# Latents phase: the last ones-matmul, square root and scaling of each RMS norm are deferred until after the next projection's matmuls

A Trainium2 kernel in raw Bass for eight cores, reviewed for correctness before it was run.

## The reference

~~~python
import jax, jax.numpy as jnp
from jax import lax
import numpy as np
D_MODEL = 2048
BATCH = 8
SEQ = 2048
DEPTH = 1
GM_WIDTH = 2048
CHUNK = 128
GM_GROUPS = 16
GM_GROUP_DIM = GM_WIDTH // GM_GROUPS
MLA_HEADS = 16
Q_LORA = 512
KV_LORA = 256
QK_NOPE = 128
QK_ROPE = 64
V_HEAD = 128
ROPE_THETA = 10000.0
Q_BLOCK = 128
D_FF = 5632
CONV_W = 3
EPS = 1e-6
N_MOD = 6
IN_SIZES = (GM_WIDTH, GM_WIDTH, Q_LORA, KV_LORA, QK_ROPE, D_MODEL, D_MODEL)
IN_COLS = sum(IN_SIZES)
IN_SPLITS = tuple(int(s) for s in np.cumsum(IN_SIZES)[:-1])
kernel_name = "hybrid_gmlp_mla_convffn_block"
def rmsnorm(x, g):
    xf = x.astype(jnp.float32)
    y = xf * lax.rsqrt(jnp.mean(xf * xf, axis=-1, keepdims=True) + EPS)
    return (y * g.astype(jnp.float32)).astype(x.dtype)
def layernorm(x, g, b):
    xf = x.astype(jnp.float32)
    mu = jnp.mean(xf, axis=-1, keepdims=True)
    var = jnp.mean(jnp.square(xf - mu), axis=-1, keepdims=True)
    y = (xf - mu) * lax.rsqrt(var + EPS)
    return (y * g.astype(jnp.float32) + b.astype(jnp.float32)).astype(x.dtype)
def rope_tables(positions, dtype):
    inv = ROPE_THETA ** (-jnp.arange(0, QK_ROPE, 2, dtype=jnp.float32) / QK_ROPE)
    ang = positions.astype(jnp.float32)[..., None] * inv
    return jnp.cos(ang).astype(dtype), jnp.sin(ang).astype(dtype)
def apply_rope(x, cos, sin):
    x1, x2 = jnp.split(x, 2, axis=-1)
    return jnp.concatenate([x1 * cos - x2 * sin, x2 * cos + x1 * sin], axis=-1)
def gmlp_spatial_gating(u, v, ln_g, ln_b, w_s, b_s):
    B, S, _ = v.shape
    v = layernorm(v, ln_g, ln_b)
    v = v.reshape(B, S // CHUNK, CHUNK, GM_GROUPS, GM_GROUP_DIM)
    mask = jnp.tril(jnp.ones((CHUNK, CHUNK), dtype=w_s.dtype))
    mixed = jnp.einsum('bnpgd,gqp->bnqgd', v, w_s * mask) + b_s.T[None, None, :, :, None]
    return u * mixed.reshape(B, S, GM_WIDTH)
def mla_attention(q_lat, kv_lat, k_pe, positions, q_norm_g, w_uq, kv_norm_g, w_ukv):
    B, S, _ = q_lat.shape
    q = (rmsnorm(q_lat, q_norm_g) @ w_uq).reshape(B, S, MLA_HEADS, QK_NOPE + QK_ROPE)
    kv = (rmsnorm(kv_lat, kv_norm_g) @ w_ukv).reshape(B, S, MLA_HEADS, QK_NOPE + V_HEAD)
    q_nope, q_pe = q[..., :QK_NOPE], q[..., QK_NOPE:]
    k_nope, v = kv[..., :QK_NOPE], kv[..., QK_NOPE:]
    cos, sin = rope_tables(positions, q.dtype)
    q_pe = apply_rope(q_pe, cos[:, :, None], sin[:, :, None])
    k_pe = apply_rope(k_pe, cos, sin)
    q = jnp.concatenate([q_nope, q_pe], axis=-1)
    k = jnp.concatenate([k_nope, jnp.broadcast_to(k_pe[:, :, None], (B, S, MLA_HEADS, QK_ROPE))], axis=-1)
    scale = (QK_NOPE + QK_ROPE) ** -0.5
    n_blocks = S // Q_BLOCK
    q_blocks = q.reshape(B, n_blocks, Q_BLOCK, MLA_HEADS, QK_NOPE + QK_ROPE).transpose(1, 0, 2, 3, 4)
    key_pos = jnp.arange(S)
    def attend(args):
        qb, i = args
        s = jnp.einsum('bqhd,bkhd->bhqk', qb, k).astype(jnp.float32) * scale
        q_pos = i * Q_BLOCK + jnp.arange(Q_BLOCK)
        causal = key_pos[None, :] <= q_pos[:, None]
        s = jnp.where(causal[None, None], s, -1e30)
        p = jax.nn.softmax(s, axis=-1).astype(v.dtype)
        return jnp.einsum('bhqk,bkhd->bqhd', p, v)
    o = lax.map(attend, (q_blocks, jnp.arange(n_blocks)))
    return o.transpose(1, 0, 2, 3, 4).reshape(B, S, MLA_HEADS * V_HEAD)
def causal_dwconv(h, w, b):
    S = h.shape[1]
    hp = jnp.pad(h, ((0, 0), (CONV_W - 1, 0), (0, 0)))
    return sum(w[k] * hp[:, k:k + S] for k in range(CONV_W)) + b
def setup_inputs(seed: int = 0) -> dict:
    key = jax.random.key(seed)
    ks = jax.random.split(key, 32)
    f32 = jnp.float32
    nrm = lambda k, shape, s: jax.random.normal(k, shape, f32) * s
    gain = lambda k, n: 1.0 + 0.02 * jax.random.normal(k, (n,), f32)
    offset = jax.random.randint(ks[2], (BATCH, 1), 0, 4096, dtype=jnp.int32)
    positions = (jnp.arange(SEQ, dtype=jnp.int32)[None, :] + offset).astype(jnp.int32)
    return {
        "x": nrm(ks[0], (BATCH, SEQ, D_MODEL), 1.0),
        "c": nrm(ks[1], (BATCH, D_MODEL), 1.0),
        "positions": positions,
        "w_ada": nrm(ks[3], (D_MODEL, N_MOD * D_MODEL), 0.5 * D_MODEL ** -0.5),
        "b_ada": nrm(ks[4], (N_MOD * D_MODEL,), 0.01),
        "pre_norm1_g": gain(ks[5], D_MODEL),
        "w_in": nrm(ks[6], (D_MODEL, IN_COLS), D_MODEL ** -0.5),
        "gm_ln_g": gain(ks[7], GM_WIDTH),
        "gm_ln_b": nrm(ks[8], (GM_WIDTH,), 0.01),
        "gm_w_s": nrm(ks[9], (GM_GROUPS, CHUNK, CHUNK), CHUNK ** -0.5),
        "gm_b_s": 1.0 + 0.02 * jax.random.normal(ks[10], (GM_GROUPS, CHUNK), f32),
        "w_branch_a": nrm(ks[11], (GM_WIDTH, D_MODEL), GM_WIDTH ** -0.5),
        "q_norm_g": gain(ks[12], Q_LORA),
        "w_uq": nrm(ks[13], (Q_LORA, MLA_HEADS * (QK_NOPE + QK_ROPE)), Q_LORA ** -0.5),
        "kv_norm_g": gain(ks[14], KV_LORA),
        "w_ukv": nrm(ks[15], (KV_LORA, MLA_HEADS * (QK_NOPE + V_HEAD)), KV_LORA ** -0.5),
        "w_branch_b": nrm(ks[16], (MLA_HEADS * V_HEAD, D_MODEL), (MLA_HEADS * V_HEAD) ** -0.5),
        "w_out": nrm(ks[17], (D_MODEL, D_MODEL), D_MODEL ** -0.5),
        "post_norm1_g": gain(ks[18], D_MODEL),
        "pre_norm2_g": gain(ks[19], D_MODEL),
        "w_up": nrm(ks[20], (D_MODEL, 2 * D_FF), D_MODEL ** -0.5),
        "conv_w": nrm(ks[21], (CONV_W, 2 * D_FF), CONV_W ** -0.5),
        "conv_b": nrm(ks[22], (2 * D_FF,), 0.01),
        "w_down": nrm(ks[23], (D_FF, D_MODEL), D_FF ** -0.5),
        "post_norm2_g": gain(ks[24], D_MODEL),
    }
def reference(x, c, positions, w_ada, b_ada, pre_norm1_g, w_in, gm_ln_g, gm_ln_b, gm_w_s, gm_b_s,
              w_branch_a, q_norm_g, w_uq, kv_norm_g, w_ukv, w_branch_b, w_out, post_norm1_g,
              pre_norm2_g, w_up, conv_w, conv_b, w_down, post_norm2_g):
    B = x.shape[0]
    mod = (jax.nn.silu(c) @ w_ada + b_ada).reshape(B, N_MOD, D_MODEL)
    shift1, scale1, gate1 = mod[:, None, 0], mod[:, None, 1], mod[:, None, 2]
    shift2, scale2, gate2 = mod[:, None, 3], mod[:, None, 4], mod[:, None, 5]
    for _ in range(DEPTH):
        h = rmsnorm(x, pre_norm1_g) * (1.0 + scale1) + shift1
        z = h @ w_in
        u, v, q_lat, kv_lat, k_pe, g_a, g_b = jnp.split(z, IN_SPLITS, axis=-1)
        y_a = gmlp_spatial_gating(jax.nn.gelu(u), jax.nn.gelu(v), gm_ln_g, gm_ln_b, gm_w_s, gm_b_s) @ w_branch_a
        y_b = mla_attention(q_lat, kv_lat, k_pe, positions, q_norm_g, w_uq, kv_norm_g, w_ukv) @ w_branch_b
        merged = jax.nn.sigmoid(g_a) * y_a + jax.nn.sigmoid(g_b) * y_b
        x = x + gate1 * rmsnorm(merged @ w_out, post_norm1_g)
        h = rmsnorm(x, pre_norm2_g) * (1.0 + scale2) + shift2
        up = causal_dwconv(h @ w_up, conv_w, conv_b)
        gate_h, val_h = jnp.split(up, 2, axis=-1)
        ffn = (jax.nn.silu(gate_h) * val_h) @ w_down
        x = x + gate2 * rmsnorm(ffn, post_norm2_g)
    return x
~~~

## The kernel before

This version passed the check below.

Parts that the change does not touch are left out, as marked.

~~~python
import numpy as np
import concourse.bass as bass
import concourse.mybir as mybir
from concourse.bass_utils import run_bass_kernel_spmd
F32 = mybir.dt.float32
BF16 = mybir.dt.bfloat16
I32 = mybir.dt.int32
AF = mybir.ActivationFunctionType
ALU = mybir.AluOpType
AX = mybir.AxisListType
SIZE = {F32: 4, I32: 4, BF16: 2}
D = 2048
S = 2048
KC = D // 128
NB = 2
NT = S // NB
NTT = NT // 128
EPS = 1e-6
D_FF = 5632
FC = D_FF // 128
DOWN_ROWS = [*range(33, 44), *range(0, 16), *range(27, 33), *range(16, 27)]
C_BADA, C_G1, C_G2, C_GP1, C_GP2, C_LNG, C_LNB, C_QG, C_KVG, C_C, C_CW, C_CB = (
    0, 96, 112, 128, 144, 160, 176, 192, 196, 198, 214, 478)
C_INV, C_SGN, C_NPI, C_NPS = 566, 567, 568, 569
NCOL = 570
# ... lines 26 to 30 left out
class Prog:
    ENG = ("pe", "act", "dve", "pool", "sp")
    def __init__(self, nc):
        self.nc = nc
        self.ops = {e: [] for e in self.ENG}
        self.sems = {e: nc.alloc_semaphore("s_" + e) for e in self.ENG}
# ... lines 37 to 43 left out
    def dsem(self, name):
        if name not in self.dsems:
            s = self.nc.alloc_semaphore("d_" + name)
# ... lines 47 to 50 left out
    def where(self, a):
# ... lines 52 to 72 left out
        run = 1
        while dims and dims[-1][0] == run:
            run *= dims.pop()[1]
        for s, c in dims:
            offs = (offs[:, None] + s * np.arange(c)[None, :]).ravel()
# ... lines 78 to 82 left out
    def _deps(self, eng, reads, writes):
# ... lines 84 to 102 left out
        if eng == "pe":
            need.pop(own, None)
        w = self.waited[eng]
        waits = []
        for s, v in need.items():
            if w.get(s, 0) < v:
                waits.append((s, v))
                w[s] = v
        return waits
# ... lines 112 to 123 left out
    def op(self, eng, fn, reads=(), writes=()):
        waits = self._deps(eng, reads, writes)
        self.cnt[eng] += 1
        sem = self.sems[eng].num
        self.ops[eng].append((waits, fn, (sem, 1)))
        self._mark(sem, self.cnt[eng], reads, writes)
    def dma(self, eng, name, fn, reads=(), writes=()):
# ... lines 131 to 133 left out
        if w.get(sem, 0) < self.dcnt[sem]:
            waits.append((sem, self.dcnt[sem]))
            w[sem] = self.dcnt[sem]
        self.dcnt[sem] += 16
        self.ops[eng].append((waits, fn, (sem, 16)))
        self._mark(sem, self.dcnt[sem], reads, writes)
    def wait_stores(self, eng, names):
        waits = [(self.dsem(n), self.dcnt[self.dsem(n)]) for n in names]
        self.ops[eng].append((waits, None, None))
    def emit(self):
        nc, ops, semobj = self.nc, self.ops, self.semobj
# ... lines 145 to 169 left out
class WPool:
    def __init__(self, P, nc, nslots, elems):
        self.P = P
        self.slots = [nc.alloc_sbuf_tensor("wslot%d" % i, [128, elems], BF16) for i in range(nslots)]
# ... lines 174 to 177 left out
    def declare(self, tag, src, kc, ncols):
        self.plan.append((tag, src, kc, ncols))
    def _issue(self, i):
        tag, src, kc, ncols = self.plan[i]
        s = i % len(self.slots)
        dst = self.slots[s][:, 0:kc * ncols].rearrange("p (k o) -> p k o", k=kc)
        self.P.dma("pool", "w%d" % s, lambda e, dst=dst, src=src: e.dma_start(out=dst, in_=src), writes=[dst])
    def next(self, tag):
        i = self.cur
        assert self.plan[i][0] == tag, (self.plan[i][0], tag)
        while self.issued < min(len(self.plan), i + 1 + len(self.slots) - self.live):
            self._issue(self.issued)
            self.issued += 1
# ... lines 191 to 194 left out
O_U, O_V, O_QL, O_KVL, O_KPE, O_GA, O_GB = 0, 2048, 4096, 4608, 4864, 4928, 6976
SCALE = float(192 ** -0.5)
PI = float(np.pi)
def build():
    nc = bass.Bass("TRN2", target_bir_lowering=False)
    P = Prog(nc)
    dt = lambda name, shape, ty, kind: nc.dram_tensor(name, shape, ty, kind=kind).ap()
# ... lines 202 to 217 left out
    gg_d = nc.dram_tensor("gg_scr", [2, D], F32).ap()
    k_d = nc.dram_tensor("k_scr", [16, 128, NT], BF16).ap()
    v_d = nc.dram_tensor("v_scr", [16, 128, 8 * 129], BF16).ap()
    wm_d = nc.dram_tensor("wm_scr", [128, 2048], BF16).ap()
    cg_d = nc.dram_tensor("cg_scr", [128, 2048], F32).ap()
    h1_d = nc.dram_tensor("h1_scr", [NTT, 128, KC * 128], BF16).ap()
    sb = lambda name, shape, ty: nc.alloc_sbuf_tensor("sb_" + name, shape, ty)
# ... lines 225 to 230 left out
    stat = sb("stat", [128, 256], F32)
    epsc = sb("epsc", [128, 1], F32)
    onef = sb("onef", [128, 1], F32)
    scf = sb("scf", [128, KC], F32)
# ... lines 235 to 242 left out
    ps = [nc.alloc_psum_tensor("ps%d" % i, [128, 512], F32) for i in range(8)]
# ... lines 244 to 268 left out
    KV = ((scr[:, 4096:6144], scr[:, 6144:8208].rearrange("p (k d) -> p k d", k=16)),
# ... lines 270 to 274 left out
    for z in (big[:, 8192:15360], scr[:, 0:7168]):
        upb.append(([[z[:, 1056 * (2 * i + k) + 28:1056 * (2 * i + k + 1)].bitcast(F32) for k in range(2)] for i in range(2)],
                    [z[:, 4224 + 1024 * i:5248 + 1024 * i].bitcast(F32) for i in range(2)], z[:, 6272:6784]))
    y2a = mrg[:, :, :].rearrange("p k t -> p (k t)").bitcast(F32).rearrange("p (q n o) -> p q n o", q=2, n=8)
# ... lines 279 to 312 left out
    def act(out, in_, func, reads=(), writes=(), **kw):
        extra = [kw[k] for k in ("scale", "bias") if k in kw and not isinstance(kw[k], float)]
        acc = [kw["accum_out"]] if "accum_out" in kw else []
        P.op("act", lambda e: e.activation(out=out, in_=in_, func=func, **kw),
             reads=[in_] + extra + list(reads), writes=[out] + acc + list(writes))
    def tt(out, in0, in1, op, eng="dve"):
        P.op(eng, lambda e: e.tensor_tensor(out=out, in0=in0, in1=in1, op=op), reads=[in0, in1], writes=[out])
    def ts(out, in0, s1, s2, op0, op1=None, eng="dve"):
# ... lines 321 to 328 left out
    def copy(out, in_, eng="dve"):
        P.op(eng, lambda e: e.tensor_copy(out=out, in_=in_), reads=[in_], writes=[out])
    def recip(out, in_):
        P.op("dve", lambda e: e.reciprocal(out=out, in_=in_), reads=[in_], writes=[out])
    def wsrc(w_d, j):
        return w_d[j].rearrange("p (k o) -> p k o", o=512)
    def consts(plan):
        if plan:
            return
        P.op("pool", lambda e: e.memset(epsc[:, :], EPS), writes=[epsc[:, :]])
        P.op("pool", lambda e: e.memset(ones[:, :], 1.0), writes=[ones[:, :]])
        P.dma("sp", "cols", lambda e: e.dma_start(out=cols[:, :], in_=cols_d), writes=[cols[:, :]])
# ... lines 341 to 354 left out
    def ada(plan, j):
# ... lines 356 to 366 left out
        P.op("pe", go, reads=[wv, scb[:, :]], writes=[out])
        tt(modc[:, 4 * j:4 * j + 4], out[:, 0:4], cols[:, C_BADA + 4 * j:C_BADA + 4 * j + 4], ALU.add)
    bgq = []
    def bg(n):
        while n > 0 and bgq:
            bgq.pop(0)()
            n -= 1
    def ada_bg(plan, j):
# ... lines 375 to 379 left out
        def piece(kc):
# ... lines 381 to 383 left out
            else:
                stt(acc, wv[:, kc, :], s, acc, ALU.mult, ALU.add)
        def total():
            out = gbank()
            def go(e):
# ... lines 389 to 391 left out
            P.op("pe", go, reads=[acc, onef[:, :]], writes=[out])
            tt(modc[:, 4 * j:4 * j + 4], out[:, 0:4], cols[:, C_BADA + 4 * j:C_BADA + 4 * j + 4], ALU.add)
        bgq.extend([lambda kc=kc: piece(kc) for kc in range(KC)])
        bgq.extend([lambda: None] * 4 + [total])
    def mod_in(sl):
        c = 16 + 48 * sl
# ... lines 398 to 403 left out
    def mod_gate(sl):
        c = 32 + 48 * sl
        out = prm[:, 2 * sl + 1, :]
        tt(out, modc[:, c:c + KC], cols[:, C_GP1 + 16 * sl:C_GP1 + 16 * sl + KC], ALU.mult)
        bank = gbank()
        f, rows = xtr[:, 7968:8224].bitcast(F32), xtr[0:16, 7712:7968].bitcast(F32)
        P.op("pe", lambda e: e.transpose(out=bank[0:16, 0:128], in_=out, identity=f), reads=[out, f], writes=[bank])
        copy(rows, bank[0:16, 0:128])
        P.dma("sp", "gg", lambda e: e.dma_start(out=gg_d[sl:sl + 1, :].rearrange("o (k p) -> (o k) p", p=128), in_=rows),
              reads=[rows], writes=[("gg", sl)])
# ... lines 414 to 417 left out
    def rstd(out, sq, n):
        act(out, sq, AF.Sqrt, scale=1.0 / n, bias=epsc[:, 0:1])
        recip(out, out)
    def turn(src, b, sl, dst):
        for half in range(2):
            pv = ps[2 * b + half][:, :].bitcast(BF16)
# ... lines 424 to 429 left out
            for k in range(8):
                kc = half * 8 + k
                o, i = dst(kc), pv[:, k * 128:(k + 1) * 128]
                if half == 0:
                    act(o, i, AF.Identity, scale=gscale(sl, kc), bias=gshift(sl, kc))
                else:
                    ts(o, i, gscale(sl, kc), gshift(sl, kc), ALU.mult, ALU.add)
# ... lines 437 to 444 left out
    def opening(plan):
# ... lines 446 to 472 left out
        for t in range(2):
            for kc in range(KC):
                o = hT[:, 4 * t:4 * t + 4, kc, :]
                if kc % 3 == 2:
                    act(o, o, AF.Identity, scale=gscale(0, kc), bias=gshift(0, kc))
                else:
                    ts(o, o, gscale(0, kc), gshift(0, kc), ALU.mult, ALU.add)
# ... lines 480 to 487 left out
    def ahead_fetch(n):
        dst = hT[:, n, :, :]
        P.dma("sp", "h1f%d" % (n % 2), lambda e: e.dma_start(out=dst, in_=h1_d[n].rearrange("p (k q) -> p k q", k=KC)),
              reads=[("h1", n)], writes=[dst])
    def gmlp_load(plan, blk):
        if plan:
# ... lines 494 to 540 left out
                    h = hT[:, n, :, :]
                    mm(out, [(h[:, kc, :], wv[:, kc, :]) for kc in range(KC)], [wv, h])
                    av = A3[:, n, j * 512:(j + 1) * 512]
                    c = 128 + 4 * n + j
                    act(av, out, AF.Gelu_apprx_tanh, accum_out=stat[:, c:c + 1])
                    act(out, av, AF.Square, accum_out=stat[:, c + 32:c + 33])
                    if j == 3 and n >= 5:
                        mix(n - 5)
                    if j == 3 and n % 4 == 3:
                        ln_stats(n // 4)
            if blk == 0 and j in (1, 2):
                ada_bg(plan, 7 + j)
    def ln_stats(b):
        s1, s2, mu, var, rsd, nb = [stat[:, 192 + 8 * k + 4 * b:196 + 8 * k + 4 * b] for k in range(6)]
        for s, c in ((s1, 128), (s2, 160)):
            part = stat[:, c + 16 * b:c + 16 * b + 16].rearrange("p (n j) -> p n j", n=4)
            P.op("dve", lambda e, s=s, part=part: e.tensor_reduce(out=s.unsqueeze(2), in_=part, axis=AX.X, op=ALU.add),
                 reads=[part], writes=[s])
        ts(mu, s1, 1.0 / 2048, None, ALU.mult)
        tt(var, mu, mu, ALU.mult)
        stt(var, s2, 1.0 / 2048, var, ALU.mult, ALU.subtract)
        act(rsd, var, AF.Sqrt, scale=1.0, bias=epsc[:, 0:1])
        recip(rsd, rsd)
        stt(nb, mu, -1.0, rsd, ALU.mult, ALU.mult)
    def mix(n):
        rsd, nb = stat[:, 224 + n:225 + n], stat[:, 232 + n:233 + n]
        ts(A3[:, n, :], A3[:, n, :], rsd, nb, ALU.mult, ALU.add)
        for q4 in range(4):
            out = ps[q4][:, :]
            def go(e, q4=q4, out=out):
                for k in range(4):
                    g = q4 * 4 + k
                    ins = e.matmul(out[:, k * 128:(k + 1) * 128], lhsT=A3[:, n, g * 128:(g + 1) * 128],
                                   rhs=WmT[:, g, :], start=True, stop=True)
                return ins
            P.op("pe", go, reads=[A3[:, n, q4 * 512:(q4 + 1) * 512], WmT], writes=[out])
        for q4 in range(4):
            o = A4[:, n, 4 * q4:4 * q4 + 4, :].rearrange("p g q -> p (g q)")
            if q4 % 2 == 0:
                act(o, ps[q4][:, :], AF.Copy)
            else:
                copy(o, ps[q4][:, :])
    def uphase(plan, blk):
        for j in range(4):
            if plan:
                wp.declare(("u", blk, j), wsrc(w_uv_d, j), KC, 512)
            else:
                wp.live = 2 if blk == 0 else 1
                wv = wp.next(("u", blk, j))
                banks(*((4, 4) if j == 0 else (0, 8)))
                cells = [(oc, t) for t in range(2) for oc in range(4)]
                for i, (oc, t) in enumerate(cells):
                    g = j * 4 + oc
                    if blk == 0:
                        bg(3)
                    elif j in (1, 2) and i % 2 == 0:
                        bg(1)
                    if blk == 0 and g == 12 and t == 1:
                        ahead_load(0)
                    out, h = gbank(), hT[:, 4 * t:4 * t + 4, :, :]
                    tb = tmpb[i % 2]
                    mm(out, [(wv[:, kc, oc * 128:(oc + 1) * 128], h[:, :, kc, :]) for kc in range(KC)], [wv, h])
                    act(tb, out, AF.Gelu_apprx_tanh)
                    if j == 0 and i < 5:
                        mix(i + 3)
                    av = A4[:, 4 * t:4 * t + 4, g, :]
                    stt(av, av, cols[:, C_LNG + g:C_LNG + g + 1], Cg[:, g:g + 1, :].broadcast_to([128, 4, 128]), ALU.mult, ALU.add)
                    tt(av, tb.rearrange("p (n q) -> p n q", n=4), av, ALU.mult)
            if blk == 0 and j in (0, 2):
                ada_bg(plan, 10 + j // 2)
    def branch(plan, blk, which, before=None):
        banks(*((4, 4) if blk == 0 and which == "a" else (2, 6) if before else (0, 8)))
        w_d = w_ag_d if which == "a" else w_bg_d
        for j in range(8):
            if plan:
                wp.declare((which, blk, j), wsrc(w_d, j), KC, 512)
            else:
                wp.live = 2 if blk == 0 else 1
                wv = wp.next((which, blk, j))
                ahead = blk == 0 and which == "a"
                if ahead:
                    if j + 1 < NTT:
                        ahead_load(j + 1)
                    rows_norm(j % 2, xs1, xn1)
                for oc in range(2):
                    o = j * 2 + oc
                    for t in range(2):
                        bg(6)
                        if ahead and oc == 1 and t == 1:
                            ahead_turn(j)
                        pg, py = gbank(), gbank()
                        tf = tmpf[t]
                        h = hT[:, 4 * t:4 * t + 4, :, :]
                        mm(pg, [(wv[:, kc, 256 + oc * 128:256 + (oc + 1) * 128], h[:, :, kc, :]) for kc in range(KC)], [wv, h])
                        if before:
                            before()
                            before = None
                            if blk == 0:
                                mod_gate_ready()
                            banks(0, 8)
                        act(tf, pg, AF.Sigmoid)
                        src = [A4[:, 4 * t:4 * t + 4, g, :] if which == "a" else oT[:, g, t * 512:(t + 1) * 512] for g in range(16)]
                        mm(py, [(wv[:, g, oc * 128:(oc + 1) * 128], src[g]) for g in range(16)], [wv] + src)
                        mo = mrg[:, o, t * 512:(t + 1) * 512]
                        if which == "a":
                            tt(mo, py, tf, ALU.mult)
                        else:
                            tt(tf, py, tf, ALU.mult)
                            tt(mo, mo, tf, ALU.add)
            if blk == 0 and j % 2 == 0:
                ada_bg(plan, (12 if which == "a" else 16) + j // 2)
    def rope_tables(T0):
        P.dma("sp", "posi", lambda e: e.dma_start(out=posi, in_=pos_d[:, T0:T0 + NT].partition_broadcast(128)), writes=[posi])
        copy(angf, posi)
        ts(angf, angf, cols[:, C_INV:C_INV + 1], None, ALU.mult)
        HI = 6.28125
        LO = float(2 * np.pi - 6.28125)
        ts(targ, angf, float(1 / (2 * np.pi)), None, ALU.mult)
        copy(posi, targ)
        copy(targ, posi)
        stt(angf, targ, -HI, angf, ALU.mult, ALU.add)
        stt(angf, targ, -LO, angf, ALU.mult, ALU.add)
        ts(angf, angf, -PI, PI, ALU.max, ALU.min)
        ts(targ, angf, PI / 2, 2 * PI, ALU.is_gt, ALU.mult)
        stt(targ, angf, PI / 2, targ, ALU.add, ALU.subtract)
        ts(targ, targ, -PI, PI, ALU.max, ALU.min)
        def sines():
            act(sin_s, angf, AF.Sin)
            act(cos2, targ, AF.Sin)
        return sines
    def latents(plan, blk):
        banks(2, 6)
        T0 = blk * NT
        wblk = []
        wp.live = 2
        for j in range(2):
            if plan:
                wp.declare(("lat", blk, j), wsrc(w_lat_d, j), KC, 512)
            else:
                wblk.append(wp.next(("lat", blk, j)))
        wp.live = 1
        if plan:
            return
        wq, wk = wblk
        sines = rope_tables(T0)
        for t in range(2):
            h = hT[:, 4 * t:4 * t + 4, :, :]
            tsl = slice(t * 512, (t + 1) * 512)
            asl = slice(T0 + t * 512, T0 + (t + 1) * 512)
            def norm(nch, w, gcol, dst, bank, tf, n):
                def total(c):
                    P.op("pe", lambda e: e.matmul(bank, lhsT=ones[:, :], rhs=sqb[c % 2], start=(c == 0), stop=(c == nch - 1)),
                         reads=[ones[:, :], sqb[c % 2]], writes=[bank])
                for c in range(nch):
                    out = gbank()
                    mm(out, [(w[:, kc, c * 128:(c + 1) * 128], h[:, :, kc, :]) for kc in range(KC)], [w, h])
                    act(sqb[c % 2], out, AF.Square)
                    act(dst(c), out, AF.Copy, scale=cols[:, gcol + c:gcol + c + 1])
                    if c >= 1:
                        total(c - 1)
                total(nch - 1)
                act(tf, bank, AF.Sqrt, scale=1.0 / n, bias=epsc[:, 0:1])
                recip(tf, tf)
                for c in range(nch):
                    tt(dst(c), dst(c), tf, ALU.mult)
            norm(4, wq, C_QG, lambda c: qgT[:, c, tsl], ps[0][:, :], tmpf[0], 512)
            norm(2, wk, C_KVG, lambda c: kvgT[:, c, asl], ps[1][:, :], tmpf[1], 256)
            if t == 0:
                sines()
        for t in range(2):
            h = hT[:, 4 * t:4 * t + 4, :, :]
            tsl = slice(t * 512, (t + 1) * 512)
            asl = slice(T0 + t * 512, T0 + (t + 1) * 512)
            out = gbank()
            mm(out, [(wk[:, kc, 256:384], h[:, :, kc, :]) for kc in range(KC)], [wk, h])
            stt(tmpf[0], out, cols[:, C_SGN + 1:C_SGN + 2], cos2[:, tsl], ALU.mult, ALU.mult)
            for a, b in ((slice(0, 64), slice(64, 128)), (slice(64, 128), slice(0, 64))):
                stt(tmpf[1][a, :], out[b, :], cols[b, C_SGN:C_SGN + 1], sin_s[b, tsl], ALU.mult, ALU.mult)
            tt(kpe_dup[:, asl], tmpf[0], tmpf[1], ALU.add)
    def attention(plan, blk):
        T0 = blk * NT
        nk512 = (T0 + NT) // 512
        if plan:
            for pr in range(8):
                wp.declare(("pair", blk, pr), w_pair_d[pr].rearrange("p (k o) -> p k o", k=1), 1, 2560)
                if blk == 0 and pr in (2, 4, 6, 7):
                    ada(True, 20 + (pr - 1) // 2)
            return
        for i in range(2):
            one = KV[i][1][:, :, 128:129]
            P.op("pool", lambda e, one=one: e.memset(one, 1.0), writes=[one])
        wcur = {}
        rot["lo"], rot["cnt"] = 2, 6
        def weights(pr):
            if pr not in wcur:
                w = wp.next(("pair", blk, pr))[:, 0, :]
                wcur[pr] = [w[:, a:b].rearrange("p (k o) -> p k o", k=k) for a, b, k in
                            ((0, 1024, 4), (1024, 1536, 4), (1536, 2048, 2), (2048, 2560, 2))]
            return wcur[pr]
        over = [-1]
        def move(name, d, s, key, out):
            if out:
                P.dma("sp", name, lambda e: e.dma_start(out=d, in_=s), reads=[s], writes=[key])
            else:
                assert key[0] == "k" or over[0] >= key[1] - 2
                P.dma("sp", name, lambda e: e.dma_start(out=s, in_=d), reads=[key], writes=[s])
        def gen(h):
            pr, hd = h // 2, h % 2
            Kh, Vh = KV[hd]
            dsl = slice(hd * 128, (hd + 1) * 128)
            def nope(t):
                qn = weights(pr)[0]
                out, q = gbank(), qgT[:, :, t * 512:(t + 1) * 512]
                mm(out, [(qn[:, c, dsl], q[:, c, :]) for c in range(4)], [qn, q])
                copy(QnT[hd][:, t * 512:(t + 1) * 512], out)
            def rope(pr, t):
                tsl = slice(t * 512, (t + 1) * 512)
                got = []
                def turn_q(i):
                    p0 = slice(64 * i, 64 * i + 64)
                    tt(Qr[pr % 2][i][0:64, tsl], got[0][p0, :], cos2[p0, tsl], ALU.mult)
                    tt(Qr[pr % 2][i][64:128, tsl], got[0][p0, :], sin_s[p0, tsl], ALU.mult)
                def first():
                    q = qgT[:, :, tsl]
                    w = weights(pr)[1]
                    got.append(gbank(8))
                    mm(got[0], [(w[:, c, :], q[:, c, :]) for c in range(4)], [w, q])
                    turn_q(0)
                return [first, lambda: turn_q(1)]
            def keys(kt):
                kn = weights(pr)[2]
                out, kv = gbank(), kvgT[:, :, kt * 512:(kt + 1) * 512]
                mm(out, [(kn[:, c, dsl], kv[:, c, :]) for c in range(2)], [kn, kv])
                o = Kh[:, kt * 512:(kt + 1) * 512]
                if kt == 0:
                    act(o, out, AF.Copy)
                else:
                    copy(o, out)
            def values(kt):
                assert over[0] >= h - 2
                vv = weights(pr)[3]
                out, kv = gbank(), kvgT[:, :, kt * 512:(kt + 1) * 512]
                def go(e):
                    for i in range(4):
                        for c in range(2):
                            ins = e.matmul(out[:, i * 128:(i + 1) * 128], lhsT=kv[:, c, i * 128:(i + 1) * 128], rhs=vv[:, c, dsl],
                                           start=(c == 0), stop=(c == 1))
                    return ins
                P.op("pe", go, reads=[vv, kv], writes=[out])
                o, src = Vh[:, 4 * kt:4 * kt + 4, 0:128], out.rearrange("p (i d) -> p i d", i=4)
                if blk == 0:
                    act(o, src, AF.Copy)
                else:
                    copy(o, src)
            work = [lambda t=t: nope(t) for t in range(2)]
            tail = []
            if h == 0:
                r0, r1 = rope(pr, 0), rope(pr, 1)
                work = [r0[0], r1[0]] + work
                tail = [r0[1], r1[1]]
            elif hd == 0:
                r1 = rope(pr, 1)
                work = [r1[0], work[0], r1[1], work[1]]
            elif pr < 7:
                tail = rope(pr + 1, 0)
            own = range(T0 // 512, nk512)
            K0, V0 = Kh[:, 0:NT], Vh[:, 0:8, :].rearrange("p k d -> p (k d)")
            if blk == 0:
                for kt in own:
                    work += [lambda kt=kt: keys(kt), lambda kt=kt: values(kt)]
                work.append(lambda: (move("ks%d" % hd, k_d[h], K0, ("k", h), True), move("vs%d" % hd, v_d[h], V0, ("v", h), True)))
            else:
                work = [lambda: move("kl%d" % hd, k_d[h], K0, ("k", h), False)] + work + [lambda kt=kt: keys(kt) for kt in own]
                work += [lambda: move("vl%d" % hd, v_d[h], V0, ("v", h), False)] + [lambda kt=kt: values(kt) for kt in own]
            return work + tail
        pend, late = [], []
        hold = [0]
        po = [ps[0][:, :], ps[1][:, :]]
        def scores(h, t, kb, qa, k):
            hd = h % 2
            i = kb - qa
            c0 = 128 * i if i > 0 else 0
            qsl = slice(t * 512 + c0, (t + 1) * 512)
            out, pt = gbank(), ptile[k % 6]
            ks = slice(kb * 128, (kb + 1) * 128)
            Kh, Qh, Rh = KV[hd][0][:, ks], QnT[hd][:, qsl], Qr[h // 2 % 2][hd][:, qsl]
            kp = kpe_dup[:, ks]
            def go(e):
                e.matmul(out[:, c0:512], lhsT=Kh, rhs=Qh, start=True, stop=False)
                return e.matmul(out[:, c0:512], lhsT=kp, rhs=Rh, start=False, stop=True)
            P.op("pe", go, reads=[Kh, kp, Qh, Rh], writes=[out])
            act(pt[:, c0:512], out[:, c0:512], AF.Exp, scale=SCALE)
            if i >= 0:
                d = pt[:, c0:c0 + 128]
                tt(d, d, causal[:, :], ALU.min)
            return pt, max(i, 0)
        def attend(h, t, kb, nkb, pt, s0):
            v = KV[h % 2][1][:, kb, :]
            def go(e):
                for s in range(s0, 4):
                    ins = e.matmul(po[s // 2][:, s % 2 * 256:s % 2 * 256 + 129], lhsT=pt[:, s * 128:(s + 1) * 128], rhs=v,
                                   start=(kb == 0 and s % 2 == 0), stop=(kb == nkb - 4 + s), skip_group_check=True)
                return ins
            P.op("pe", go, reads=[pt[:, s0 * 128:512], v], writes=po)
            if kb == nkb - 1:
                for b in range(2):
                    o3 = po[b].rearrange("p (s c) -> p s c", s=2)
                    rs = stat[:, 48 + 2 * b:50 + 2 * b]
                    recip(rs.unsqueeze(2), o3[:, :, 128:129])
                    tt(ons[t][:, 2 * b:2 * b + 2, :], o3[:, :, 0:128], rs.unsqueeze(2).broadcast_to([128, 2, 128]), ALU.mult)
                late.append([6, lambda: turn_o(h, t)])
                if t == 1:
                    over[0] = h
        def turn_o(h, t):
            out = gbank().bitcast(BF16)[:, 0:512]
            def go(e):
                for s in range(4):
                    ins = e.transpose(out=out[:, s * 128:(s + 1) * 128], in_=ons[t][:, s, :], identity=ident[:, :])
                return ins
            P.op("pe", go, reads=[ons[t][:, :, :], ident[:, :]], writes=[out])
            copy(oT[:, h, t * 512:(t + 1) * 512], out)
        def drain():
# ... lines 863 to 865 left out
            for _ in range(2):
                if len(pend) > 3 and hold[0] == 0:
                    ent = pend.pop(0)
                    attend(*ent)
                    if ent[2] == ent[3] - 1:
                        hold[0] = 2
        def step():
            for ent in late:
                ent[0] -= 1
            while late and late[0][0] <= 0:
                late.pop(0)[1]()
        wp.live = 2
        for w in gen(0):
            w()
        k = 0
        for h in range(16):
            nxt = gen(h + 1) if h < 15 else []
            steps = sum((T0 + 512 * t) // 128 + 4 for t in range(2))
            done, total = 0, len(nxt)
            for t in range(2):
                qa = (T0 + 512 * t) // 128
                nkb = qa + 4
                for kb in range(nkb):
                    pt, s0 = scores(h, t, kb, qa, k)
                    k += 1
                    pend.append((h, t, kb, nkb, pt, s0))
                    drain()
                    step()
                    done += 1
                    while nxt and len(nxt) > (steps - 2 - done) * total / steps:
                        nxt.pop(0)()
            while nxt:
                nxt.pop(0)()
            if blk == 0 and h % 4 == 3:
                ada(False, 20 + h // 4)
        wp.live = 1
        def ending():
            while pend:
                attend(*pend.pop(0))
            while late:
                late.pop(0)[1]()
        return ending
    def sumsq(bank, c):
        act(bank, bank, AF.Square, accum_out=stat[:, c:c + 1])
    def row_rstd(c, n):
        rs = stat[:, c:c + 1]
# ... lines 912 to 919 left out
    def wout_phase(plan, blk):
# ... lines 921 to 928 left out
        def part(j, n):
            out, m = gbank(), mrg[:, :, n * 128:(n + 1) * 128]
            mm(out, [(m[:, kc, :], wv[j][:, kc, :]) for kc in range(KC)], [wv[j], m])
            tt(y1[:, n, j * 512:(j + 1) * 512], out, gg1b[:, j * 512:(j + 1) * 512], ALU.mult)
            sumsq(out, 64 + 4 * n + j)
        xs3 = [scr[:, 0:4096].bitcast(F32), xtr[:, 4096:8192].bitcast(F32), scr[:, 4096:8192].bitcast(F32)]
# ... lines 935 to 937 left out
        def finish(n):
# ... lines 939 to 942 left out
            if n < NTT:
                p4 = stat[:, c:c + 4]
                P.op("dve", lambda e: e.tensor_reduce(out=rs, in_=p4, axis=AX.X, op=ALU.add), reads=[p4], writes=[rs])
                act(rs, rs, AF.Sqrt, scale=1.0 / D, bias=epsc[:, 0:1])
            if m >= 0:
                act(sq, sq, AF.Sqrt, scale=1.0 / D, bias=epsc[:, 0:1])
            if n < NTT:
                recip(rs, rs)
                xb, r0 = xs3[n % 3], T0 + n * 128
            if m >= 0:
                recip(sq, sq)
            if n < NTT:
                stt(xb, y1[:, n, :], rs, xb, ALU.mult, ALU.add)
                P.dma("sp", "st%d" % (n % 3), lambda e: e.dma_start(out=out_d[r0:r0 + 128, :], in_=xb), reads=[xb], writes=[("x1", r0)])
            if m >= 0:
                act(xn[m % 2], xs3[m % 3], AF.Copy, scale=sq)
                if m + 3 < NTT:
                    load(m + 3)
# ... lines 961 to 975 left out
        def modulate(t, every):
            for kc in range(KC):
                o = mrg[:, kc, t * 512:(t + 1) * 512]
                if kc % every == every - 1:
                    act(o, o, AF.Identity, scale=gscale(1, kc), bias=gshift(1, kc))
                else:
                    ts(o, o, gscale(1, kc), gshift(1, kc), ALU.mult, ALU.add)
# ... lines 983 to 1000 left out
        finish(NTT)
        def last():
            turn2(7, 0)
            modulate(1, 3)
        return [lambda: turn2(6, 0), last]
    def ffn_up(plan, blk, rest):
        nj = FC // 2
# ... lines 1008 to 1014 left out
        def cell(wv, j, f2, t):
# ... lines 1016 to 1019 left out
            for gv in range(2):
# ... lines 1021 to 1024 left out
                act(hk[:, 2:514], out, AF.Copy)
                act(yb[gv], out, AF.Identity, scale=cols[:, C_CW + 176 + ch:C_CW + 177 + ch], bias=cols[:, C_CB + ch:C_CB + ch + 1])
                for tap in (1, 0):
                    stt(yb[gv], hk[:, tap:tap + 512], cols[:, C_CW + 88 * tap + ch:C_CW + 88 * tap + ch + 1],
                        yb[gv], ALU.mult, ALU.add)
                copy(halo[:, ch, :], hk[:, 512:514])
            act(sgb, yb[0], AF.Silu)
            tt(gT(f)[:, t * 512:(t + 1) * 512], sgb, yb[1], ALU.mult)
        wp.live = 2
        w01 = [wp.next(("up", blk, j)) for j in range(2)]
        for t in range(2):
            for j in range(2):
                for f2 in range(2):
                    cell(w01[j], j, f2, t)
                    if rest:
                        rest.pop(0)()
        banks(0, 8)
        wp.live = 1
# ... lines 1043 to 1047 left out
    def ffn_down(plan, blk):
# ... lines 1049 to 1059 left out
        for oq in range(4):
# ... lines 1061 to 1064 left out
            if oq == 3 and blk == 1:
                cuts = ((0, 16), (16, 16), (32, 12))
                wvs = []
                for k0, kn in cuts:
                    if plan:
                        wp.declare(("dn", blk, oq, k0), dsrc(oq, k0, kn), kn, 512)
                    else:
                        wvs.append(wp.next(("dn", blk, oq, k0)))
                if plan:
                    return
                for k in range(2):
                    x1_load(blk, k)
                for n in range(NTT):
                    out = ps[n][:, :]
                    for (k0, kn), wv in zip(cuts, wvs):
                        part(out, wv, n, k0, kn)
                    tt(y2q, out, gc, ALU.mult)
                    sumsq(out, 64 + 4 * n + oq)
                    for h in range(2):
                        out_piece(blk, 2 * n + h)
                return
            for q in range(4):
# ... lines 1087 to 1090 left out
                for n in range(NTT):
                    out = ps[n][:, :]
                    part(out, wv, n, 11 * q, 11)
                    if q == 3:
                        tt(y2(blk, oq, n), out, gc, ALU.mult)
                        sumsq(out, 64 + 4 * n + oq)
                if oq == 3 and q == 1:
# ... lines 1098 to 1165 left out
def make_in_maps(inp, cores):
# ... lines 1167 to 1174 left out
    for pr in range(8):
        parts = []
        hs = (2 * pr, 2 * pr + 1)
        parts.append(np.concatenate([w_uq[:, h * 192:h * 192 + 128] for h in hs], axis=1))
        parts.append(np.concatenate([w_uq[:, h * 192 + 128:h * 192 + 192] for h in hs], axis=1))
        parts.append(np.concatenate([w_ukv[:, h * 256:h * 256 + 128] for h in hs], axis=1))
        parts.append(np.concatenate([w_ukv[:, h * 256 + 128:h * 256 + 256] for h in hs], axis=1))
        w_pair[pr] = np.concatenate([chunked(a).reshape(128, -1) for a in parts], axis=1)
    def fuse(wb, g0):
# ... lines 1184 to 1194 left out
    for b in cores:
# ... lines 1196 to 1216 left out
        m["cols"] = cols
        maps.append(m)
    return maps
def kernel(**inputs):
# ... lines 1221 to 1225 left out
~~~

## The change

After the last chunk of a norm, PE has to wait for ScalarE to square that chunk before it can run the final ones-matmul. The change packs that matmul, the square root, the reciprocal and the scaling into a `root` closure. The closure runs once the next projection's sixteen matmuls have been queued, so PE has work during the wait. The last pending closure is flushed after the first key-rope projection.

~~~diff
--- before.py
+++ after.py
@@ -682,8 +682,9 @@
         if plan:
             return
         wq, wk = wblk
         sines = rope_tables(T0)
+        last = []
         for t in range(2):
             h = hT[:, 4 * t:4 * t + 4, :, :]
             tsl = slice(t * 512, (t + 1) * 512)
             asl = slice(T0 + t * 512, T0 + (t + 1) * 512)
@@ -693,17 +694,21 @@
                          reads=[ones[:, :], sqb[c % 2]], writes=[bank])
                 for c in range(nch):
                     out = gbank()
                     mm(out, [(w[:, kc, c * 128:(c + 1) * 128], h[:, :, kc, :]) for kc in range(KC)], [w, h])
+                    while last:
+                        last.pop()()
                     act(sqb[c % 2], out, AF.Square)
                     act(dst(c), out, AF.Copy, scale=cols[:, gcol + c:gcol + c + 1])
                     if c >= 1:
                         total(c - 1)
-                total(nch - 1)
-                act(tf, bank, AF.Sqrt, scale=1.0 / n, bias=epsc[:, 0:1])
-                recip(tf, tf)
-                for c in range(nch):
-                    tt(dst(c), dst(c), tf, ALU.mult)
+                def root():
+                    total(nch - 1)
+                    act(tf, bank, AF.Sqrt, scale=1.0 / n, bias=epsc[:, 0:1])
+                    recip(tf, tf)
+                    for c in range(nch):
+                        tt(dst(c), dst(c), tf, ALU.mult)
+                last.append(root)
             norm(4, wq, C_QG, lambda c: qgT[:, c, tsl], ps[0][:, :], tmpf[0], 512)
             norm(2, wk, C_KVG, lambda c: kvgT[:, c, asl], ps[1][:, :], tmpf[1], 256)
             if t == 0:
                 sines()
@@ -712,8 +717,10 @@
             tsl = slice(t * 512, (t + 1) * 512)
             asl = slice(T0 + t * 512, T0 + (t + 1) * 512)
             out = gbank()
             mm(out, [(wk[:, kc, 256:384], h[:, :, kc, :]) for kc in range(KC)], [wk, h])
+            while last:
+                last.pop()()
             stt(tmpf[0], out, cols[:, C_SGN + 1:C_SGN + 2], cos2[:, tsl], ALU.mult, ALU.mult)
             for a, b in ((slice(0, 64), slice(64, 128)), (slice(64, 128), slice(0, 64))):
                 stt(tmpf[1][a, :], out[b, :], cols[b, C_SGN:C_SGN + 1], sin_s[b, tsl], ALU.mult, ALU.mult)
             tt(kpe_dup[:, asl], tmpf[0], tmpf[1], ALU.add)
~~~

## The check

The check is the build for the chip, then a run in the instruction-level simulator with its race detector on. The run must end, and the outputs must be finite and agree with the reference within bounds. The ways it can end:

A. it passes
B. a data race: two accesses to the same memory (SBUF, PSUM or DRAM) that nothing orders, a PSUM bank conflict among them
C. a semaphore race: a wait that different increments can meet, or an increment or clear that is not ordered with a wait and can change what the wait sees
D. deadlock or hang: instructions wait on each other for ever, whether the build finds the cycle, the simulator stops, or the run times out
E. NaN or inf turns up in an output or on the way
F. wrong values: finite, but they differ from the reference by more than the check allows
G. a read of memory that was never written or still holds another tile's data, or an access out of bounds
H. the build refuses the kernel: no space, an operand or instruction that the hardware rules do not allow, or a check of the builder such as low-precision accumulation
I. the chip stops the program with an error

## The review, before the run

**Order of deferred calls.** Four closures are made per block: q0, kv0, q1 and kv1. q0 runs inside the kv norm of t=0, and kv0 inside the q norm of t=1. q1 runs inside the kv norm of t=1, and kv1 in the second `for t` loop at t=0. Each runs once and none is left over.

**Captured names (least trust).** `nch`, `bank`, `tf`, `n`, `dst` and `total` belong to one call of `norm`, so they are safe. However, `dst` is `lambda c: kvgT[:, c, asl]`, and `asl` is a local of `latents` that both loops reassign. The lambda reads it when called.
- q0 and q1 run before `tsl` changes, so they are right.
- kv0 runs after t=1 has set `asl` to T0+512..T0+1024. Its `tt(dst(c), dst(c), tf, ALU.mult)` reads and writes the second half of `kvgT`, using the first half's reciprocal roots.
- kv1 runs after the second loop has reset `asl` to T0..T0+512. It scales the first half by the second half's roots.

The first half therefore gets the rstd of tokens 512 later, and the second half is never normalised. `act(dst(c), out, AF.Copy, ...)` in the t=1 kv norm overwrites what kv0 wrote there.

**Unwritten read.** In block 0, kv0 touches `kvgT[:, c, 512:1024]` before the t=1 kv norm first writes it. The allocation is not shown. The absolute index `T0 + t * 512` suggests a buffer spanning both blocks, like `kpe_dup`. If nothing else shares it, those bytes are still the simulator's NaN fill, and the DVE multiply reads and writes NaN. If it overlays older float32 rows, their low halves read as bf16 can be non-finite too. The NaN does not reach the output, because the Copy replaces it, so only a check on intermediate values would stop there.

**Size of the wrong values otherwise.** `kv_lat` has an rms near 1.09 and varies about 5% per token over 256 channels. The first half is off by about 6–7% per token and the second by about 9%. K and V both inherit this, and block 1 reloads it from `k_d` and `v_d`. Early tokens average few keys, so y_b is several percent off there. Later tokens dilute it roughly as 1/sqrt(n), and the gate near 0.3 shrinks it further. A loose bound could miss this.

**Checked and safe.**
- `sqb`: both norms end on `sqb[1]`. The closure reads it before the next norm writes `sqb[0]`, and `_deps` orders the later `sqb[1]` write.
- Accumulation in `ps[0]` and `ps[1]`: `banks(2, 6)` keeps `gbank()` off both. The Trainium skill's PSUM page makes groups clash only within a bank and quadrant, and each bank holds one open group.
- `tmpf`: q uses `tmpf[0]` and kv uses `tmpf[1]`. kv1 is flushed before `stt(tmpf[0], out, ...)` and before `tmpf[1]` is rewritten.
- `out` held across the flush: six rotating banks, and `root` takes none.
- `sines()` now precedes kv0. It writes only `sin_s` and `cos2`, which already had to survive the t=1 norms.
- Races: every access passes its real APs to `P.op`, so even the misplaced multiply is ordered against the later Copy.
- Semaphores and deadlock: no DMA or weight slot moves. Waits only target operations already recorded.
- Build: shapes and dtypes are the same; the wrong slice is also 512 wide.

The fault is certain; the doubt is over which symptom appears first. The NaN read in block 0 comes well before any output comparison.

A 0.13, B 0.02, C 0.01, D 0.01, E 0.39, F 0.33, G 0.10, H 0.01, I 0.00

Forecast: E

## The result

The version read memory that it had not written, or went out of bounds.

~~~text
RuntimeError: Attempt to read data for sbuf tensor sb_kvgT (id: 22) accessed memory that's uninitialized
~~~

## The repair

A later version passed the same check. Against the failing version:

~~~diff
--- before.py
+++ after.py
@@ -702,20 +702,20 @@
                     if c >= 1:
                         total(c - 1)
                 def root():
                     total(nch - 1)
                     act(tf, bank, AF.Sqrt, scale=1.0 / n, bias=epsc[:, 0:1])
                     recip(tf, tf)
                     for c in range(nch):
                         tt(dst(c), dst(c), tf, ALU.mult)
                 last.append(root)
-            norm(4, wq, C_QG, lambda c: qgT[:, c, tsl], ps[0][:, :], tmpf[0], 512)
-            norm(2, wk, C_KVG, lambda c: kvgT[:, c, asl], ps[1][:, :], tmpf[1], 256)
+            norm(4, wq, C_QG, lambda c, s=tsl: qgT[:, c, s], ps[0][:, :], tmpf[0], 512)
+            norm(2, wk, C_KVG, lambda c, s=asl: kvgT[:, c, s], ps[1][:, :], tmpf[1], 256)
             if t == 0:
                 sines()
         for t in range(2):
             h = hT[:, 4 * t:4 * t + 4, :, :]
             tsl = slice(t * 512, (t + 1) * 512)
             asl = slice(T0 + t * 512, T0 + (t + 1) * 512)
             out = gbank()
             mm(out, [(wk[:, kc, 256:384], h[:, :, kc, :]) for kc in range(KC)], [wk, h])
             while last:
~~~

## Why

**The fault.** The change moves the scaling step `tt(dst(c), dst(c), tf, ALU.mult)` into `root`, which runs later. For the kv norm, `dst` is `lambda c: kvgT[:, c, asl]`. Here `asl` is a local of `latents` that both `for t in range(2)` loops reassign, and Python looks it up when the lambda is called. The lambda was already there before the change. It was safe then because the scaling ran inside `norm`, while `asl` still held the slice of that trip.

**Order of events with T0 = 0 (block 0).**
1. At t=0 `asl` is 0:512. The q norm appends its root. The kv norm flushes that root after its first `mm`, then writes `kvgT[:, c, 0:512]` with `act(dst(c), out, AF.Copy, ...)` for both chunks, and appends its own root.
2. At t=1 `asl` becomes 512:1024. The q norm queues its first `mm`, and `while last: last.pop()()` runs the kv root of t=0.
3. That root issues `total`, the square root and the reciprocal, which use `bank` and `tf` of the right norm. Then `tt` evaluates `dst(0)`, now `kvgT[:, 0, 512:1024]`, as both input and output.
4. Those columns are first written by the Copy of the t=1 kv norm, which comes later in the code.

The first access in that wrong slice is therefore a read of unwritten bytes, which matches the message about `sb_kvgT`. The message names neither block nor instruction. Block 0 is an inference, because the driver loop is not printed: block 0 stores the keys and values that block 1 reloads, so it runs first. The same slip in block 1 would touch columns 1536:2048.

A second misplacement would follow. The kv root of t=1 runs in the second loop, where `asl` has been reset to T0..T0+512. It would scale the first half with the second half's roots, and the second half would stay unscaled. The run stopped before showing this (not run).

**The repair.** `lambda c, s=asl: kvgT[:, c, s]` fixes the slice when the lambda is made, so each kv root reads and writes the half its own norm wrote. This cures the fault: the operand is now the correct memory, already written by the Copy, and the scaling pairs each half with its own roots. The repaired version passed the whole check, output comparison included. Nothing was zero-filled to quiet the message.

The companion edit, `lambda c, s=tsl: qgT[:, c, s]`, has nothing to do with the failure. The q roots are flushed inside the kv norm of the same trip, before `tsl` changes, so both forms give the same slice. It guards against a later move of the flush. No run tried the `asl` edit alone. The deferral, the two flush points and the `root` closure are unchanged, so the reordering of PE work was not at fault.

**Not settled.** No run shows how far the outputs would have been off without the memory check, or whether they would have exceeded the bounds.

## On a chip

Yes, by the code (not run on a chip): the multiply on the unwritten half would be overwritten by the later Copy, but the first half of each block's keys and values latents would end up scaled with the second half's roots and the second half left unscaled. K and V would be wrong with no error that anything shown would raise; the size of the output error is not shown.

## The review in hindsight

The review found the cause and the place but chose the wrong letter. Its decisive step was right: it worked out for each of the four closures what its captured slice, `tsl` or `asl`, holds at the flush, and it said that kv0 "touches `kvgT[:, c, 512:1024]` before the t=1 kv norm first writes it."

The step that went wrong was "the DVE multiply reads and writes NaN", followed by "only a check on intermediate values would stop there." It assumed that an unwritten read goes through and is noticed only as a NaN. The simulator refused the read itself. The paragraph was headed "Unwritten read", which is case G in so many words, yet G got 0.10 against 0.39 for E.

Its reservation that `kvgT` might overlay other data is answered by the message, which calls the bytes uninitialized. The allocation is among the lines left out, so that doubt was fair before the run.

The separation of the q closures (right slice) from the kv closures (wrong slice) was also right: the q half of the repair changes no operand.

## What to carry to other kernels

When inline code is moved into a closure that runs on a later trip, list every name it reaches, including those inside lambdas passed in, and ask what each holds at the flush. Bind loop-dependent slices by default argument, as `lambda c, s=asl:` does here. A wrong slice in a buffer that is filled half by half can show first as a read of the half not yet written. Such a read can be refused outright, before any NaN or wrong output is seen.
